# A change to a kernel

A Trainium2 kernel in raw Bass. Each change is traced through the code before it is run; then its result is given, and at the end why.

## The inputs

From the reference program:

~~~python
D_MODEL = 1024
BATCH = 1
SEQ = 256
DEPTH = 1
D_MIX = 2 * D_MODEL
ATTN_WIDTH = D_MIX // 2
SB_HEAD_DIM = 64
SB_HEADS = ATTN_WIDTH // SB_HEAD_DIM
SB_BLOCK = 128
SSD_WIDTH = D_MIX - ATTN_WIDTH
SSD_HEAD_DIM = 64
SSD_HEADS = SSD_WIDTH // SSD_HEAD_DIM
SSD_GROUPS = 2
SSD_STATE = 128
SSD_CONV_K = 4
SSD_CHUNK = 128
SSD_CONV_CH = SSD_WIDTH + 2 * SSD_GROUPS * SSD_STATE
IN_SPLITS = (ATTN_WIDTH, ATTN_WIDTH, ATTN_WIDTH, SSD_WIDTH, SSD_WIDTH,
             SSD_GROUPS * SSD_STATE, SSD_GROUPS * SSD_STATE, SSD_HEADS)
D_IN = sum(IN_SPLITS)
MEM_LEN = 256
XA_HEADS = 4
XA_HEAD_DIM = D_MODEL // XA_HEADS
D_FF = 2816
EPS = 1e-6
ATTN_HEADS = 8
ATTN_KV_HEADS = 2
ATTN_GROUP = ATTN_HEADS // ATTN_KV_HEADS
ATTN_HEAD_DIM = 64
ATTN_WIDTH_2 = ATTN_HEADS * ATTN_HEAD_DIM
KV_WIDTH = ATTN_KV_HEADS * ATTN_HEAD_DIM
WINDOW = 128
ATTN_BLOCK = 128
HGRN_HEADS = 4
HGRN_DK = 128
HGRN_DV = 128
HGRN_WIDTH = HGRN_HEADS * HGRN_DK
HGRN_V_WIDTH = HGRN_HEADS * HGRN_DV
def setup_inputs(seed=0):
    out = dict(first_inputs(seed))
    for name, value in second_inputs(seed + 1).items():
        if name != "x":
            out[name + "_2"] = value
    return out
def setup_inputs(seed=0):
    import zlib
    import numpy as np
    out = dict(_drawn_inputs(seed))
    spreads = {}
    factors = {'ffn1_pre_g': 2.783,
     'ffn1_post_g': 3.715,
     'conv_b': 3.043,
     'ssd_norm_g': 3.923,
     'attn_norm_g': 4.078,
     'mix_post_g': 3.105,
     'xa_pre_g': 3.593,
     'xa_post_g': 3.559,
     'ffn2_pre_g': 4.792,
     'ffn2_post_g': 16.88,
     'norm_mix_g_2': 5.718,
     'attn_sinks_2': 109.515,
     'hgrn_lb_logits_2': 8.0,
     'hgrn_norm_g_2': 8.0,
     'norm_ffn_g_2': 31.904,
     'norm_final_g_2': 23.091}
    for name, (base, spread) in spreads.items():
        noise = np.random.default_rng([zlib.crc32(name.encode()), seed]).standard_normal(out[name].shape)
        drawn = base * np.exp(spread * noise) if base else spread * noise
        out[name] = __import__('jax').numpy.asarray(drawn.astype(out[name].dtype))
    for name, factor in factors.items():
        out[name] = (out[name] * factor).astype(out[name].dtype)
    return out
~~~

## The kernel

This version passes the check below. Parts that the changes do not touch are left out, as marked.

~~~python
import collections
import math
from contextlib import ExitStack
import concourse.bass as bass
from concourse import mybir
F32 = mybir.dt.float32
U32 = mybir.dt.uint32
I32 = mybir.dt.int32
F32R = mybir.dt.float32r
ALU = mybir.AluOpType
ACT = mybir.ActivationFunctionType
AX = mybir.AxisListType
P = 128
D = 1024
# ... lines 15 to 29 left out
        self.engine, self.own, self.n, self.met, self.named = engine, own, 0, {}, {}
    def wait_ge(self, sem, value):
        if self.met.get(sem, 0) < value:
            self.met[sem] = value
            self.engine.wait_ge(sem, value)
# ... lines 35 to 38 left out
    def nth(self, name, k):
        return self.named[name][k - 1] if k > 0 else 0
def build(nc, A, out):
    with ExitStack() as ctx:
        body(nc, ctx, A, out)
def weight_plan(A):
    plan, first = [], {}
    def cols(name, w, a, n, kt=8):
        first.setdefault(name, len(plan))
# ... lines 48 to 54 left out
    def rows(name, w, j0, n):
        first.setdefault(name, len(plan))
# ... lines 57 to 65 left out
    ffn("ffn1", A["ffn1_w_gu"][0], A["ffn1_w_down"][0])
    cols("w_in", A["w_in"][0], 0, 2048)
    blocks(A["w_in"][0], 2048, 2048)
    cols("w_in", A["w_in"][0], 4096, 1536)
    first["mem"] = len(plan)
    plan.append(A["mem"][0].rearrange("(h p) d -> p h d", p=P))
    kv, wo = A["xa_wkv"][0], A["w_out"][0]
# ... lines 73 to 78 left out
    cols("wq", A["xa_wq"][0], 0, 1024)
    rows("wo", A["xa_wo"][0], 0, 8)
    ffn("ffn2", A["ffn2_w_gu"][0], A["ffn2_w_down"][0])
    w2 = A["w_in_2"][0]
    first["w_in_2"] = len(plan)
# ... lines 84 to 89 left out
    rows("w_out_2", A["w_out_2"][0], 0, 2)
    cols("w_in_2", w2, 4608, 256)
    cols("proj", A["w_attn_proj_2"][0], 0, 1024, 4)
    cols("proj", A["w_hgrn_proj_2"][0], 0, 1024, 4)
    rows("w_out_2_rest", A["w_out_2"][0], 2, 6)
    cols("peer_q", A["w_peer_q_2"][0], 0, 2048)
    return plan, first
def body(nc, ctx, A, out):
    S = Signals(nc, ctx)
    pe, act, dve = Lane(nc.tensor, S["tensor"]), Lane(nc.scalar, S["scalar"]), Lane(nc.vector, S["vector"])
    pool, sp = Lane(nc.gpsimd, None), Lane(nc.sync, None)
    plan, first = weight_plan(A)
    both_tables = nc.dram_tensor("both_tables", (16384, 2 * D), F32, kind="Internal").ap()
# ... lines 103 to 106 left out
    H = sb("H", [P, 2, D])
    XN = sb("XN", [P, 2, D])
    JA = sb("JA", [P, D])
    GB = sb("GB", [P, 2, D])
    PG = sb("PG", [P, 160])
    cst = sb("cst", [P, 8, P])
    small = sb("small", [P, 512])
# ... lines 114 to 124 left out
    GS = sb("GS", [P, 20, D])
# ... lines 126 to 169 left out
    scr = [[sm(8) for _ in range(4)] for _ in range(2)]
# ... lines 171 to 177 left out
    qT, kT, Z = ar(0, 8, 256), ar(2048, 8, 256), ar(4096, 2, D)
# ... lines 179 to 182 left out
    xc, xn, bn = ar(6144, 12, 256), ar(9216, 2, D), ar(11264, 256)
    xraw = [ar(11520 + 259 * i, 259) for i in range(3)]
    V = Y = XN
# ... lines 186 to 190 left out
    M0 = RAW[:, first["mem"] % NRAW, :].rearrange("p (h d) -> p h d", h=2)
    cb = ar(13322, 4, P)
    Mb = [ar(2048 + 512 * i, 4, P) for i in range(2)]
    xw, st = JA[:, :], ar(1024, D)
# ... lines 195 to 215 left out
    xn2 = (JA[:, :], ar(0, D))
# ... lines 217 to 219 left out
    at = [10752]
    def a2(*shape):
        at[0] += math.prod(shape)
        return ar(at[0] - math.prod(shape), *shape)
    def a2u(n):
        at[0] += n
        return AU[:, at[0] - n:at[0]]
    iot = a2(16)
    ioti = a2u(16).bitcast(I32)
    un = [dict(V=a2(2, 16), I=a2u(32), IF=a2(2, 16), best=a2(16), pos=a2u(16), pp=a2u(32), pf=a2(2, 16),
               sel=a2(2, 16), idx=a2u(16), e=a2(16), s=a2(1), r=a2(1), nb=a2(1), a=a2(16), g=a2(16), w=a2(16))
          for _ in range(3)]
    cand = [a2(256), a2(256)]
    oh = a2(2, 16, 16)
    diag = [a2(P) for _ in range(8)]
    spots = [GS[:, 2 * i:2 * i + 2, :].rearrange("p a b -> p (a b)") for i in range(6)]
    spots.append(ar(4608, 2 * D))
    OVER_W3 = len(spots) - 1
    EARLY = len(spots)
    assert at[0] <= 14604
    SCALES = {"ffn1": 0, "mix": 1, "ffn2": 2, "mix2": 3}
    NORM = {n: i for i, n in enumerate(("ffn1_pre", "ffn1_post", "mix_pre", "mem", "ssd", "ssd1", "mix_post", "xa_pre",
                                        "xa_post", "ffn2_pre", "ffn2_post", "mix2_pre", "peer", "final"))}
    PRE = {"xa": 0}
    POST = {"ffn1": 0, "mix": 1, "xa": 2, "ffn2": 3}
    TURN = {"ffn1": 0, "mix": 1, "mem": 2, "xa": 3, "ffn2": 4, "mix2": 5, "peer": 6}
    ACC = {"ffn1": 0, "w_out": 11, "wo": 19, "ffn2": 23}
    ACC_END = {"ffn1": 11, "mix": 19, "xa": 23, "ffn2": 34}
    MEM = first["mem"]
    PQ = first["peer_q"]
    NSPLIT = PQ - 1
    def load_of(k):
        return k if k < MEM else k + 1
    WBUF = [(WH[:, i, :], WL[:, i, :]) for i in range(NCONV)]
    WBUF += [tuple(YY[:, a:a + 8, :].rearrange("p a b -> p (a b)") for a in (b, b + 8)) for b in (16, 0)]
    W2 = [first["w_out_2"] - 1] + [first["w_out_2_rest"] - 1 + i for i in range(3)]
    WBUF += [(W3[:, 0:2048], W3[:, 2048:4096])]
    buf_of = {W2[0]: 2, W2[3]: 3, W2[1]: 4}
    in_turn = [k for k in range(NSPLIT) if k not in buf_of]
    buf_of.update({k: i % NCONV for i, k in enumerate(in_turn)})
    def before_in_buf(k):
        return next((j for j in range(k - 1, -1, -1) if buf_of[j] == buf_of[k]), None)
    QW = [RAW[:, (PQ + i) % NRAW, :] for i in range(4)]
    QW += [GS[:, a + 2 * buf_of[k]:a + 2 * buf_of[k] + 2, :].rearrange("p a n -> p (a n)")
           for k in in_turn[-2:] for a in (12, 16)]
    spots += QW
    DVE_HI = range(first["w_in"] + 13, first["w_in"] + 19)
    gone = {}
# ... lines 268 to 277 stand in the diff
        SCHEDULE += [("items", range(j, t)), ("tile", (i, 0)), ("items", range(t, t + 2)), ("tile", (i, 1)),
                     ("items", range(t + 2, t + 4)), ("evict", i), ("items", range(t + 4, t + 5)), ("scores", i),
# ... lines 280 to 288 stand in the diff
    slot, slot_free, pe_no, unit_done = {}, {}, {}, {}
    fills, left, ring = [0] * len(spots), {s: OPEN[s][1] for s in OPEN}, collections.deque()
    for row in range(256):
        ring.extendleft(sorted((s for s in OPEN if OPEN[s][0] == row), key=lambda s: (OPEN[s][1][1], s), reverse=True))
# ... lines 293 to 299 stand in the diff
            unit_done[row // 16] = (row + 1) // 2
    FINISH = {150: 0, 154: 1, 171: 2, 170: 3}
    CHOOSE = {max(1, 16 * m - 23): m for m in range(1, 16)}
    GATES = {max(5, 16 * m - 18): m for m in range(1, 16)}
    raw_n, raw_at = [0] * NRAW, []
    for n, src in enumerate(plan):
        raw_n[n % NRAW] += 64 if type(src) is tuple else 16
        raw_at.append(raw_n[n % NRAW])
    def both(f, i, r, up):
        return 4 * (NFF * f + i) + 2 * up + r + 1
    def pe_program():
        freed = [(S["const"], 0)] * 8
        taken = [0]
        def ring(*banks):
            n = [0]
            def nxt():
                n[0] += 1
                return banks[(n[0] - 1) % len(banks)]
            return nxt
        ball, b47, b03, b45 = ring(*range(8)), ring(4, 5, 6, 7), ring(0, 1, 2, 3), ring(5, 4)
        zb, yb, b67 = ring(0, 1, 2, 3), ring(6, 7), ring(6, 7)
        def mm(out_, lhsT, rhs, start, stop=True):
            return nc.tensor.matmul(out_, lhsT, rhs, start=start, stop=stop, skip_group_check=True)
        def mm3(out_, w, x, start, stop):
            mm(out_, w[0], x[0], start, False)
            mm(out_, w[0], x[1], False, False)
            return mm(out_, w[1], x[0], False, stop)
        def mm2(b, w, c, start, stop):
# ... lines 328 to 333 left out
        def wait_warm(b, n):
            pe.wait_ge(*freed[b])
            pe.wait_ge(S["const"], 13)
            for _ in range(n):
# ... lines 338 to 394 left out
        def accumulate(name, jp, total, x, at, ready, n):
# ... lines 396 to 401 left out
            for half in range(2):
                for jj in range(2):
                    for nb in range(2):
                        ins = mm3x(bank[2 * half + nb], wcols(w, jj, nb * 512, 512), xtok(x, at + jj, half),
                                   jp == 0 and jj == 0, jp == total - 1 and jj == 1)
                ins.then_inc(pe.own, pe.mark("acc"))
        def turn(src, name, ready, n, banks):
            q = TURN[name]
            for pr in range(4):
                i = at_bank["turn", q, pr] = banks()
# ... lines 412 to 421 left out
        def turn_x():
            for pr in range(4):
                i = at_bank["turn", 0, pr] = ball()
# ... lines 425 to 432 left out
        def turn_raw(name, post, banks):
            q = TURN[name]
            ii = [banks() for _ in range(4)]
            for half in range(2):
                for pr in range(4):
                    pe.wait_ge(S["post" if pr > 1 else "post_left"], 2 * post + half + 1)
                    at_bank["turn", q, pr] = ii[pr]
# ... lines 440 to 446 left out
                if half == 0:
                    for _ in range(4):
# ... lines 449 to 451 left out
        def row_scale(name, b):
            at_bank["rb", name] = b
            pe.wait_ge(*freed[b])
            pe.wait_ge(S["rstd"], 2 * NORM[name + "_pre"] + 2)
# ... lines 456 to 510 left out
        for _ in product(tile2, 4, nt, ball, "win", 4, lambda j: (S["k_out"], j + 1)):
            pass
        for _ in wide(2, nt, ball, "win", 8, lambda j: (S["v_out"], j + 1)):
# ... lines 514 to 521 left out
        def at_values(h):
# ... lines 523 to 527 left out
            mm(bank[6][o:o + 64, 0:256], V[:, 0, 64 * h:64 * h + 64], at_[i][:, 0:256], True)
            mm(bank[6][o:o + 64, 128:256], V[:, 1, 64 * h:64 * h + 64], at_[i][:, 256:384], False).then_inc(pe.own, pe.mark("att_pv"))
# ... lines 530 to 571 left out
        turn(M0, "mem", "mn", 2, zb)
        i = at_bank["dt"]
        pe.wait_ge(S["dt_heads"], 1)
        for half in range(2):
# ... lines 576 to 578 left out
        def kv(n, banks):
            for _ in product(tile2 if n < 4 else nat2, 1, TURN["mem"], banks, "kv_mm", n, lambda j: (S["kv_out"], n + 1)):
# ... lines 581 to 686 left out
        turn(XN, "xa", "xn", 2 * PRE["xa"] + 2, b03)
        for _ in product(tile2, 4, TURN["xa"], b03, "xq_mm", 0, lambda j: (S["xq"], j + 1)):
            pass
        for half in range(2):
# ... lines 691 to 703 left out
        for half in range(2):
# ... lines 705 to 738 left out
        for _ in product(tile2, 2, nt, ball, "win2", 0, lambda j: (S["aq"], j + 1)):
# ... lines 740 to 746 left out
        for half in range(2):
# ... lines 748 to 773 left out
        for _ in wide(1, nt, ball, "win2", 3, lambda j: (S["f_sig"], j + 1)):
            pass
        for _ in wide(1, nt, ball, "win2", 5, lambda j: (S["hv"], j + 1)):
            pass
        for _ in product(tile2, 2, nt, ball, "win2", 7, lambda j: (S["hq"], j + 1)):
            pass
        for _ in product(tile2, 2, nt, ball, "win2", 9, lambda j: (S["hg"], j + 1)):
# ... lines 781 to 810 left out
        for half in range(2):
# ... lines 812 to 845 left out
        for _ in product(tile2, 1, nt, b67, "win2", 11, lambda j: (S["ga"], 1)):
            pass
        for half in range(2):
# ... lines 849 to 920 left out
        def out_half(half, jp, end, parts=((0, 0), (0, 1), (1, 0), (1, 1))):
            w = operand(W2[jp], 2)
            for jj, nb in parts:
                first = jp == 2 and jj == 0
                if first:
                    pe.wait_ge(*freed[2 * half + nb])
                ins = mm3x(bank[2 * half + nb], wcols(w, jj, nb * 512, 512), xtok(NT, 2 * jp + jj, half),
                           first, end and jj == 1)
# ... lines 929 to 962 left out
        def scores(i, halves, banks):
            b = at_bank["psc", i, halves[0]] = banks()
            pe.wait_ge(*freed[b])
            pe.wait_ge(S["pq"], SCORED[i, halves[0]] + 1)
# ... lines 967 to 972 left out
            ins.then_inc(pe.own, pe.mark("psc_mm"))
            freed[b] = (S["psc"], SCORED[i, halves[0]] + 1)
# ... lines 975 to 977 left out
        def first_query(i, half, w, banks):
# ... lines 979 to 985 left out
            ins.then_inc(pe.own, pe.mark("pq_mm"))
            freed[b] = (S["pq"], SCORED[i, half] + 1)
        def leading_query(w):
            for r in range(2):
# ... lines 990 to 993 left out
                ins.then_inc(pe.own, pe.mark("pq_mm" if r else "pq_first"))
                freed[r] = (S["pq"], r + 1)
            pe.wait_ge(S["keysT"], 4)
            for r in range(2):
# ... lines 998 to 1002 left out
                ins.then_inc(pe.own, pe.mark("psc_mm" if r else "psc_first"))
                freed[4 + r] = (S["psc"], r + 1)
            out_half(1, 2, False, ((1, 1),))
        def query():
            b01 = ring(0, 1)
            pe.wait_ge(S["xn"], 4)
            w0 = query_w(0)
            leading_query(w0)
            out_half(1, 1, False)
            out_half(1, 0, False)
            add_h1()
            out_half(1, 3, True)
            w1 = query_w(1)
            first_query(1, 0, w1, b01)
            scores(1, (0,), b01)
            turn_half(1)
        asked = {}
        def query_tile(i, r):
            if r == 0:
                asked[i] = query_w(i), b03()
                at_bank["pq", i, 0] = asked[i][1]
                pe.wait_ge(*freed[asked[i][1]])
            w, b = asked[i]
            for c in range(8):
                pe.wait_ge(S["xf_act"], 2)
                pe.wait_ge(S["xf_dve"], 2)
                ins = mm(bank[b][:, r * 256:r * 256 + 256], w[:, c, r * 128:r * 128 + 128], XF[:, c, :], c == 0, c == 7)
            if r == 1:
                ins.then_inc(pe.own, pe.mark("pq_mm"))
                freed[b] = (S["pq"], SCORED[i, 0] + 1)
# ... lines 1033 to 1039 stand in the diff
                for i in (4 + 2 * half, 5 + 2 * half):
                    pe.wait_ge(*freed[i])
                if half:
                    pe.wait_ge(S["dot"], 64)
            pe.wait_ge(S["diag"], nd // 2 + 1)
            pe.wait_ge(S["gather%d" % s], v)
            for nb in range(1 if j - LAG in SHARED else 0, 2):
                ins = mm(bank[4 + 2 * half + nb], diag[nd % 8], spots[s][:, D + nb * 512:D + nb * 512 + 512], lead,
                         j - LAG in (127, 255 if nb else SHARED[0] - 1))
            if nd % 2:
                ins.then_inc(pe.own, pe.mark("v_mm"))
        for what, n in SCHEDULE:
            if what == "query":
                query()
            if what == "tile":
                query_tile(*n)
            if what == "first":
                first_query(n, 1, query_w(n), b03)
            if what == "score_first":
                scores(n, (1,), b03)
            if what == "scores":
                scores(n, (0, 1), b03)
            if what == "items":
                for j in n:
                    item(j)
    def raw_view(n):
        kt = 8 if type(plan[n]) is tuple else plan[n].shape[1]
        return RAW[:, n % NRAW, :].rearrange("p (k n) -> p k n", k=kt), kt
    def conv(x, k, kt):
        return WBUF[buf_of[k]][x].rearrange("p (k n) -> p k n", k=kt)
    def act_program():
        cursor = [0]
        def hi():
# ... lines 1073 to 1084 left out
        def square(name, half, src, to, sem, n, junk=JA):
            q = 2 * NORM[name] + half
# ... lines 1087 to 1096 left out
        def turn(name, gain, pairs=range(4)):
            q = TURN[name]
            for pr in pairs:
                b = bank[at_bank["turn", q, pr]]
# ... lines 1101 to 1157 left out
        nc.scalar.dma_start(H[:, 1, :], A["x"][0, P:2 * P, :]).then_inc(S["x1"], 16)
        for name, n in GAINS:
            nc.scalar.dma_start(AR[col[name]:col[name] + n, 2048:2176],
                                A[name][0].rearrange("(c p) -> c p", p=P)).then_inc(
                                    S["gains" if col[name] else "gain0"], 16)
        nc.scalar.dma_start(AR[0:48, 2176:2304], A["conv_w"][0].rearrange("k (c p) -> (k c) p", p=P)).then_inc(S["gains"], 16)
        turn("ffn1", "ffn1_pre_g", (0, 1))
# ... lines 1165 to 1168 left out
        turn("ffn1", "ffn1_pre_g", (2, 3))
        for v, name, n in ((dtb, "dt_bias", 16), (alog, "a_log", 16), (dsk, "d_skip", 16), (sink, "attn_sinks_2", 8)):
            nc.scalar.dma_start(v, A[name][0].unsqueeze(0).broadcast_to([P, n])).then_inc(S["head_rows"], 16)
        nc.scalar.dma_start(LB[:, :, :], A["hgrn_lb_logits_2"].unsqueeze(0).broadcast_to([P, 2, 512])).then_inc(S["head_rows"], 16)
        ffn(0)
        postnorm("ffn1")
        nc.scalar.dma_start(wdt, A["w_in"][0].rearrange("(c p) n -> p c n", p=P)[:, :, 5632:5648]).then_inc(S["wdt"], 16)
        turn("mix", "mix_pre_g")
# ... lines 1177 to 1180 left out
        act.wait_ge(S["rstd"], 2 * NORM["mix_pre"] + 2)
# ... lines 1182 to 1218 left out
        for j in range(6):
            if j in (2, 3, 4):
                hi()
            if j == 5:
                for half in range(2):
                    square("mem", half, M0[:, half, :], ssm[:, half:half + 1], S["raw%d" % (MEM % NRAW)], raw_at[MEM])
                for half in range(2):
                    act.wait_ge(S["rstd"], 2 * NORM["mem"] + half + 1)
# ... lines 1227 to 1234 left out
        turn("mem", "mem_g")
# ... lines 1236 to 1244 left out
        nc.scalar.activation(sqb, bank[7][:, 0:256], ACT.Sqrt, scale=1.0 / D, bias=eps_c).then_inc(S["rb_sqrt"], 1)
# ... lines 1246 to 1308 left out
        for _ in range(3):
# ... lines 1310 to 1315 left out
        turn("xa", "xa_pre_g")
# ... lines 1317 to 1322 left out
        for half in range(2):
# ... lines 1324 to 1338 left out
        for _ in range(2):
            hi()
        postnorm("xa")
        turn("ffn2", "ffn2_pre_g")
        ffn(1)
        postnorm("ffn2")
        turn("mix2", "norm_mix_g_2")
        nc.scalar.dma_start(keys, A["peer_keys_2"][0].rearrange("a h n d -> n (a h) d")).then_inc(S["keys"], 16)
# ... lines 1347 to 1359 left out
        act.wait_ge(S["rstd"], 2 * NORM["mix2_pre"] + 2)
        for half in range(2):
# ... lines 1362 to 1365 left out
        for j in range(2):
            hi()
            mx, sm_, _, es = scr[j]
# ... lines 1369 to 1379 left out
        for half in range(2):
# ... lines 1381 to 1399 left out
        for half in range(2):
# ... lines 1401 to 1412 left out
                act.wait_ge(S["kinv"], 2)
            nc.scalar.activation((ga if j < 4 else gh)[:, 2 * (j % 4):2 * (j % 4) + 2, :], two(bank[at_bank["win2", 11 + j]]),
                                 ACT.Sigmoid).then_inc(S["ga" if j < 4 else "gh"], 1)
        for jp in range(2):
            act.wait_ge(pe.own, pe.nth("across", 7))
            nc.scalar.activation(JA[:, 512 * jp:512 * jp + 512], bank[4 + jp], ACT.Square).then_inc(S["ob_sq"], 1)
        hi()
        for jp in range(2):
            act.wait_ge(pe.own, pe.nth("ob_sum", jp + 1))
            act.wait_ge(pe.own, pe.nth("a_mm", 2))
            nc.scalar.activation(rb[jp], two(bank[2 + jp]), ACT.Ln, scale=1.0 / 128, bias=eps_c).then_inc(S["ob_ln"], 1)
        for jp in range(2):
            act.wait_ge(S["ob_ln"], jp + 1)
            nc.scalar.activation(rb[jp], rb[jp], ACT.Exp, scale=-0.5).then_inc(act.own, act.mark("rb"))
        for jp in range(2):
            act.wait_ge(S["yh_f"], jp + 1)
            nc.scalar.activation(yh[0][:, 2 * jp:2 * jp + 2, :], rb[jp], ACT.Copy).then_inc(act.own, act.mark("yh_hi"))
            hi()
        for p in range(4):
            if p:
                hi()
            act.wait_ge(S["mg"], p + 1)
            nc.scalar.activation(XH[:, 2 * p:2 * p + 2, :], mt[p % 2], ACT.Copy).then_inc(act.own, act.mark("mg_hi"))
        def turn_half(half):
# ... lines 1437 to 1444 stand in the diff
                                 two(bank[at_bank["pq", i, half]][:, 0:256]), ACT.Copy).then_inc(S["pq"], 1)
        def first_scores(i, half):
            act.wait_ge(pe.own, pe.nth("psc_mm", SCORED[i, half]))
            nc.scalar.activation(SC[half][:, head_rows(i), :],
                                 two(bank[at_bank["psc", i, half]][:, half * 256:half * 256 + 256]),
                                 ACT.Copy, scale=rs[:, half:half + 1]).then_inc(S["psc"], 1)
        def squares(half):
            square("peer", half, H[:, half, :], ssq[:, half:half + 1], S["h2"], 2 * half + 2, pair[3 - half])
        turn_half(0)
        squares(0)
        def xn_out(half):
            act.wait_ge(*(S["psc"], 11) if half else (S["mg"], 2))
            act.wait_ge(S["xn"], half + 4)
            act.wait_ge(S["rstd"], 2 * NORM["peer"] + half + 1)
            nc.scalar.activation(xn_ps[half], xn2[half], ACT.Copy, scale=rs[:, half:half + 1]).then_inc(
                act.own, act.mark("xn_out"))
        xn_out(0)
        def query():
            for r in range(2):
                act.wait_ge(pe.own, pe.nth("pq_mm" if r else "pq_first", 1))
                nc.scalar.activation(qp[:, r, 0:128], bank[r][:, 0:128], ACT.Copy).then_inc(S["pq"], 1)
            for r in range(2):
                act.wait_ge(pe.own, pe.nth("psc_mm" if r else "psc_first", 1))
                nc.scalar.activation(SC[0][:, 14 + r, :], bank[4 + r][:, 0:128], ACT.Copy, scale=rs[:, 0:1]).then_inc(S["psc"], 1)
            act.wait_ge(pe.own, pe.nth("out1", 4))
            nc.scalar.activation(H[:, 1, :], pair[1], ACT.Copy).then_inc(S["h2"], 2)
            squares(1)
            gates(0)
            first_query(1, 0)
            first_scores(1, 0)
            turn_half(1)
# ... lines 1476 to 1482 stand in the diff
            b = bank[at_bank["psc", i, 0]]
            act.wait_ge(S["rstd"], 2 * NORM["peer"] + 2)
            nc.scalar.activation(SC[0][:, head_rows(i), :], two(b[:, 0:256]), ACT.Copy, scale=rs[:, 0:1])
            nc.scalar.activation(SC[1][:, head_rows(i), :], two(b[:, 256:512]), ACT.Copy,
                                 scale=rs[:, 1:2]).then_inc(S["psc"], 1)
        def gates(n):
            x = un[n % 3]
            act.wait_ge(S["best"], n + 1)
            nc.scalar.activation(x["nb"], x["best"][:, 0:1], ACT.Copy, scale=-1.0).then_inc(act.own, act.mark())
            act.wait_ge(act.own, act.n)
            nc.scalar.activation(x["e"], x["best"], ACT.Exp, bias=x["nb"], accum_out=x["s"]).then_inc(act.own, act.mark("gate_e"))
        def finish(h):
            if h == 0:
                square("final", 0, H[:, 0, :], ssq[:, 0:1], S["out_sum"], 1)
                return
            act.wait_ge(act.own, act.nth("ssq", 2 * NORM["final"] + 1))
            for q in range(2):
                act.wait_ge(*(S["out_sum"], 2) if q else (S["v_add"], len(SHARED)))
                nc.scalar.activation(JA[:, 512 * q:512 * q + 512], H[:, 1, 512 * q:512 * q + 512], ACT.Square,
                                     accum_out=scr[0][0][:, q:q + 1]).then_inc(act.own, act.mark("ssq" if q else "ssq_left"))
            act.wait_ge(S["rstd"], 2 * NORM["final"] + 2)
            act.wait_ge(S["out_sum"], 3)
            nc.scalar.activation(H[:, 1, 512:1024], GB[:, 0, 512:1024], ACT.Copy,
                                 scale=rs[:, 1:2]).then_inc(act.own, act.mark("out_right"))
            act.wait_ge(act.own, act.nth("out_right", 1))
            nc.scalar.dma_start(out[0, P:2 * P, 512:1024], H[:, 1, 512:1024]).then_inc(S["out"], 16)
        def item(j):
            n, kk = j // 16, j % 16
            if on_pe(j) and j % 2 == 0:
                m, mk = (j - LAG) // 16, (j - LAG) % 16
                nd = pe_no[j - LAG]
                act.wait_ge(S["w"], BATCHES * m + mk // LAG + 1)
                act.wait_ge(pe.own, pe.nth("v_mm", nd // 2 - 3))
                for r in range(2):
                    ins = nc.scalar.activation(diag[(nd + r) % 8], ident, ACT.Copy, scale=un[m % 3]["w"][:, mk + r:mk + r + 1])
                ins.then_inc(S["diag"], 1)
            if j in GATES:
                gates(GATES[j])
            if j == 100:
                xn_out(1)
            if j in FINISH and FINISH[j] == 0:
                finish(0)
            if j < 256 and kk % LAG == LAG - 1:
                v = slice(kk - LAG + 1, kk + 1)
                act.wait_ge(S["dot"], (j + 1) // 2)
                nc.scalar.activation(un[n % 3]["g"][:, v], un[n % 3]["a"][:, v], ACT.Gelu).then_inc(act.own, act.mark("gelu"))
        for what, n in SCHEDULE:
            if what == "query":
                query()
            if what == "evict":
                evict(n)
            if what == "evict_first":
                first_query(n, 1)
            if what == "keep_first":
                first_scores(n, 1)
            if what == "keep":
                keep(n)
            if what == "items":
                for j in n:
                    item(j)
        finish(1)
    def dve_program():
        cursor = [0]
        def lo():
            k = cursor[0]
            cursor[0] += 1
            n = load_of(k)
            v, kt = raw_view(n)
            if k in DVE_HI:
                dve.wait_ge(S["raw%d" % (n % NRAW)], raw_at[n])
                dve.wait_ge(pe.own, pe.nth(*gone[before_in_buf(k)]))
                nc.vector.tensor_copy(conv(0, k, kt), v).then_inc(dve.own, dve.mark())
                dve.wait_ge(dve.own, dve.n)
            else:
                if k in W2[2:]:
                    dve.wait_ge(S["w2_hi"], W2.index(k) - 1)
                else:
                    dve.wait_ge(act.own, act.nth("hi", k + 1 - (len(DVE_HI) if k >= DVE_HI.stop else 0)))
            nc.vector.tensor_tensor(conv(1, k, kt), v, conv(0, k, kt).bitcast(F32), ALU.subtract).then_inc(S["lo"], 1)
        def mean_sq(name, half, ms, ss, n, coef=1.0):
            dve.wait_ge(act.own, act.nth("ssq", 2 * NORM[name] + half + 1))
            nc.vector.tensor_scalar(ms, ss, 1.0 / (n * coef * coef), EPS / (coef * coef), ALU.mult,
                                    ALU.add).then_inc(dve.own, dve.mark("msq"))
        def prenorm(name):
            for half in range(2):
                mean_sq(name + "_pre", half, msq[:, half:half + 1], ssq[:, half:half + 1], D)
                dve.wait_ge(S["rstd"], 2 * NORM[name + "_pre"] + half + 1)
                nc.vector.tensor_scalar(XN[:, half, :], H[:, half, :], rs[:, half:half + 1], None,
                                        ALU.mult).then_inc(S["xn"], 1)
        def scales(name, coef):
            for half in range(2):
                mean_sq(name + "_pre", half, msq[:, half:half + 1], ssq[:, half:half + 1], D)
# ... lines 1575 to 1581 left out
        def postnorm(name, row, coef):
            for half in range(2):
                if name.startswith("ffn"):
                    dve.wait_ge(act.own, act.nth("ssq", 2 * NORM[name + "_post"] + half + 1))
                    nc.vector.tensor_scalar(msq[:, half:half + 1], ssq[:, half:half + 1], 1.0 / (D * coef * coef),
                                            pre_eps[:, half:half + 1], ALU.mult, ALU.add).then_inc(dve.own, dve.mark("msq"))
                else:
                    mean_sq(name + "_post", half, msq[:, half:half + 1], ssq[:, half:half + 1], D, coef)
                dve.wait_ge(S["row%d" % (row % 2)], 16 * (row // 2 + 1))
                nc.vector.tensor_tensor(XN[:, half, :], pair[half], GB[:, row % 2, :], ALU.mult).then_inc(S["post_g"], 1)
                dve.wait_ge(S["rstd"], 2 * NORM[name + "_post"] + half + 1)
# ... lines 1593 to 1597 left out
        def turn(name, gain, pairs=range(4)):
# ... lines 1599 to 1601 left out
            for pr in pairs:
                b = bank[at_bank["turn", q, pr]]
# ... lines 1604 to 1685 left out
        turn("ffn1", "ffn1_pre_g", (0, 1))
# ... lines 1687 to 1691 left out
        turn("ffn1", "ffn1_pre_g", (2, 3))
        ffn(0)
        postnorm("ffn1", 0, 0.5)
        turn("mix", "mix_pre_g")
# ... lines 1696 to 1714 left out
        for j in range(4):
            lo()
            if j % 2:
                for half in range(2):
                    dve.wait_ge(pe.own, pe.nth("win", 8 + j + 1) if half else pe.nth("win_half", 1 + j // 2))
                    nc.vector.tensor_scalar(V[:, half, 256 * j - 256:256 * j + 256], bank[at_bank["win", 7 + j + half]],
# ... lines 1721 to 1734 left out
        for j in range(6):
            if j < 5:
                lo()
            else:
                for half in range(2):
                    mean_sq("mem", half, msm[:, half:half + 1], ssm[:, half:half + 1], D)
# ... lines 1741 to 1759 left out
        turn("mem", "mem_g")
        dve.wait_ge(pe.own, pe.nth("dt_t", 1))
        dve.wait_ge(S["head_rows"], 80)
        dve.wait_ge(S["rstd"], 2 * NORM["mix_pre"] + 2)
        for half in range(2):
# ... lines 1765 to 1836 left out
        def scale_y(i):
            c, g = i // 2, i % 2
            Yv = Y[:, c, g * 512:g * 512 + 512]
            dve.wait_ge(S["rstd"], 2 * NORM["ssd"] + i + 1)
# ... lines 1841 to 1869 left out
        for _ in range(3):
# ... lines 1871 to 1875 left out
        turn("xa", "xa_pre_g")
        for j in range(4):
            lo()
        for half in range(2):
# ... lines 1880 to 1885 left out
        for half in range(2):
            _, sm_, rc, _ = scr[half]
# ... lines 1888 to 1903 left out
        for _ in range(2):
            lo()
        postnorm("xa", 2, 1.0)
        turn("ffn2", "ffn2_pre_g")
        ffn(1)
        postnorm("ffn2", 3, 0.5)
        turn("mix2", "norm_mix_g_2")
# ... lines 1911 to 1920 left out
        dve.wait_ge(S["rstd"], 2 * NORM["mix2_pre"] + 2)
        b = bank[at_bank["win2", 2]]
        nc.vector.tensor_tensor(ak, b[:, 0:256], RB["mix2"], ALU.mult)
        for half in range(2):
# ... lines 1925 to 1947 left out
        def row_max(half):
            mx, _, _, es = scr[half]
# ... lines 1950 to 1957 left out
        def divide(half):
            _, sm_, rc, es = scr[half]
# ... lines 1960 to 2002 left out
        for half in range(2):
# ... lines 2004 to 2081 left out
        mean_sq("peer", 0, msq[:, 0:1], ssq[:, 0:1], D)
# ... lines 2083 to 2092 left out
        def choose_first():
            x, c, k = un[0], cand[0], (SC[0][:, 14, :], SC[0][:, 15, :])
            I = two(x["I"])
            for a in range(2):
                dve.wait_ge(S["psc"], a + 1)
                nc.vector.max(x["V"][:, a, 0:8], k[a])
                nc.vector.drain()
                nc.vector.max_index(I[:, a, 0:8], x["V"][:, a, 0:8], k[a])
            nc.vector.drain()
            nc.vector.tensor_copy(x["IF"][:, :, 0:8], I[:, :, 0:8])
            nc.vector.tensor_tensor(c[:, 0:64].rearrange("p (a b) -> p a b", a=8),
                                    x["V"][:, 0, 0:8].unsqueeze(2).broadcast_to([P, 8, 8]),
                                    x["V"][:, 1, 0:8].unsqueeze(1).broadcast_to([P, 8, 8]), ALU.add)
# ... lines 2106 to 2112 left out
            for a in range(2):
                nc.vector.match_replace(k[a], x["V"][:, a, 0:8], k[a], -3.0e38)
                nc.vector.drain()
                nc.vector.max(x["V"][:, a, 8:16], k[a])
                nc.vector.drain()
                nc.vector.max_index(I[:, a, 8:16], x["V"][:, a, 8:16], k[a])
# ... lines 2119 to 2135 left out
        def sums(x, c):
            return nc.vector.tensor_tensor(c.rearrange("p (a b) -> p a b", a=16),
                                           x["V"][:, 0, :].unsqueeze(2).broadcast_to([P, 16, 16]),
                                           x["V"][:, 1, :].unsqueeze(1).broadcast_to([P, 16, 16]), ALU.add)
        def places(x, v, bits, m):
# ... lines 2141 to 2154 left out
            nc.vector.scalar_tensor_tensor(out=x["idx"][:, v], in0=x["sel"][:, 0, v], scalar=128.0, in1=x["sel"][:, 1, v],
                                           op0=ALU.mult, op1=ALU.add).then_inc(dve.own, dve.mark("idx"))
        def choose(n):
            half, head = n // 8, n % 8
            x, c = un[n % 3], cand[n % 2]
            dve.wait_ge(S["psc"], SCORED[head, half] + 1)
            for a in range(2):
                top16(SC[half][:, 14 - 2 * head + a, :], x["V"][:, a, :], x["I"][:, 16 * a:16 * a + 16])
# ... lines 2163 to 2189 left out
            nc.vector.scalar_tensor_tensor(out=x["idx"], in0=x["sel"][:, 0, :], scalar=128.0, in1=x["sel"][:, 1, :],
                                           op0=ALU.mult, op1=ALU.add).then_inc(dve.own, dve.mark("idx"))
# ... lines 2192 to 2197 left out
        def finish_last():
# ... lines 2199 to 2206 left out
            nc.vector.tensor_scalar(msq[:, 1:2], scr[0][0][:, 0:1], 1.0 / D, EPS, ALU.mult,
                                    ALU.add).then_inc(dve.own, dve.mark())
            dve.wait_ge(dve.own, dve.n)
            dve.wait_ge(act.own, act.nth("ssq", 2 * NORM["final"] + 2))
            nc.vector.scalar_tensor_tensor(out=msq[:, 1:2], in0=scr[0][0][:, 1:2], scalar=1.0 / D, in1=msq[:, 1:2],
                                           op0=ALU.mult, op1=ALU.add).then_inc(dve.own, dve.mark("msq"))
            dve.wait_ge(S["rstd"], 2 * NORM["final"] + 2)
            dve.wait_ge(S["gained"], 1)
            nc.vector.tensor_scalar(H[:, 1, 0:512], GB[:, 0, 0:512], rs[:, 1:2], None, ALU.mult).then_inc(S["out_n"], 1)
        def finish(h, stage):
            if stage == 0:
                dve.wait_ge(pe.own, pe.nth("v_mm", unit_done[8 * h + 7]))
                dve.wait_ge(S["h2"], 2 * h + 2)
                nc.vector.tensor_tensor(H[:, h, :], pair[2 + h], H[:, h, :], ALU.add).then_inc(S["out_sum"], 1)
            if stage == 1:
                mean_sq("final", h, msq[:, h:h + 1], ssq[:, h:h + 1], D)
            if stage == 3:
                dve.wait_ge(S["rstd"], 2 * NORM["final"] + h + 1)
                dve.wait_ge(S["row1"], 48)
                nc.vector.scalar_tensor_tensor(out=H[:, h, :], in0=H[:, h, :], scalar=rs[:, h:h + 1], in1=GB[:, 1, :],
                                               op0=ALU.mult, op1=ALU.mult).then_inc(S["out_n"], 1)
        nxt = [iter(())]
        def item(j):
            n, kk = j // 16, j % 16
            x = un[n % 3]
# ... lines 2232 to 2238 stand in the diff
                                                     x["a"][:, kk:kk + 1])
                if j % 2:
# ... lines 2241 to 2247 stand in the diff
                if j - LAG == SHARED[2]:
                    dve.wait_ge(dve.own, dve.nth("left_sum", 1))
                nc.vector.scalar_tensor_tensor(out=H[:, 1, 0:512], in0=spots[s][:, D:D + 512], scalar=un[m % 3]["w"][:, mk:mk + 1],
                                               in1=H[:, 1, 0:512], op0=ALU.mult, op1=ALU.add).then_inc(S["v_add"], 1)
                if j - LAG == SHARED[1]:
                    left_sum()
            next(nxt[0], None)
            if kk == 12 and n + 1 < 16:
                dve.wait_ge(act.own, act.nth("gate_e", n + 2))
                nc.vector.reciprocal(un[(n + 1) % 3]["r"], un[(n + 1) % 3]["s"])
                nc.vector.drain()
            if j in FINISH:
                finish(0, FINISH[j])
            if j < 256 and kk % LAG == LAG - 1:
                g = kk // LAG
                v = slice(LAG * g, LAG * g + LAG)
                dve.wait_ge(act.own, act.nth("gelu", BATCHES * n + g + 1))
                nc.vector.scalar_tensor_tensor(out=x["w"][:, v], in0=x["e"][:, v], scalar=x["r"], in1=x["g"][:, v],
                                               op0=ALU.mult, op1=ALU.mult).then_inc(S["w"], 1)
        for what, n in SCHEDULE:
            if what == "query" and n == 0:
                for step, _ in enumerate(choose_first()):
                    if step == 2:
                        mean_sq("peer", 1, msq[:, 1:2], ssq[:, 1:2], D)
                        dve.wait_ge(S["h2"], 4)
                        nc.vector.tensor_tensor(xn2[1], H[:, 1, :], GB[:, 0, :], ALU.mult).then_inc(S["xn"], 1)
            if what == "turn":
                turn_half(n)
            if what == "items":
# ... lines 2277 to 2279 left out
    def pool_program():
# ... lines 2281 to 2283 left out
        def rstd(name, half, dst, src):
            pool.wait_ge(S["const"], 15)
            pool.wait_ge(dve.own, dve.nth("msq", 2 * NORM[name] + half + 1))
            nc.gpsimd.tensor_tensor(dst, src, half_c[:, 0:1], ALU.pow).then_inc(S["rstd"], 1)
        def norm(name):
            for half in range(2):
                rstd(name, half, rs[:, half:half + 1], msq[:, half:half + 1])
# ... lines 2291 to 2326 left out
        for half in range(2):
            rstd("mem", half, rsm[:, half:half + 1], msm[:, half:half + 1])
# ... lines 2329 to 2335 left out
        for i in range(4):
            rstd("ssd", i, rs2[:, i:i + 1], ms2[:, i:i + 1])
# ... lines 2338 to 2346 left out
        pool.wait_ge(S["mask"], 3)
        select(ng, 128, [[-1, 256]], 1, ALU.is_ge, BIG).then_inc(S["mask"], 1)
        pool.wait_ge(S["mask"], 4)
        select(ng, 0, [[1, 256]], -1, ALU.is_gt, BIG).then_inc(S["mask"], 1)
        norm("ffn2_post")
        norm("mix2_pre")
        pool.wait_ge(S["hq"], 2)
        for jp in range(2):
            v = hq[:, 2 * jp:2 * jp + 2, :]
            pool.wait_ge(S["eb"], jp + 1)
            nc.gpsimd.tensor_tensor(v, v, eb[:, 2 * jp:2 * jp + 2, :], ALU.mult).then_inc(S["qd"], 1)
        pool.wait_ge(S["kn"], 2)
        for half in range(2):
            pool.wait_ge(S["kd_e"], half + 1)
            nc.gpsimd.tensor_tensor(kd[:, half, :], kd[:, half, :], kn[:, half, :], ALU.mult).then_inc(S["kd"], 1)
        pool.wait_ge(S["ya"], 2)
        nc.gpsimd.memset(aT, 0.0).then_inc(S["aT_0"], 1)
        rstd("peer", 0, rs[:, 0:1], msq[:, 0:1])
        nc.gpsimd.iota(ioti, pattern=[[1, 16]], base=0, channel_multiplier=0).then_inc(S["iota"], 1)
        pool.wait_ge(S["iota"], 1)
        nc.gpsimd.tensor_copy(iot, ioti).then_inc(S["iota"], 1)
        for what, n in SCHEDULE:
            if what != "items":
                continue
# ... lines 2371 to 2377 stand in the diff
                    else:
# ... lines 2379 to 2387 stand in the diff
        pool.wait_ge(S["v_add"], len(SHARED))
        pool.wait_ge(S["row1"], 48)
        nc.gpsimd.tensor_tensor(GB[:, 0, 0:512], H[:, 1, 0:512], GB[:, 1, 0:512], ALU.mult).then_inc(S["gained"], 1)
        rstd("final", 1, rs[:, 1:2], msq[:, 1:2])
    def sp_program():
        nc.sync.dma_start(H[:, 0, :], A["x"][0, 0:P, :]).then_inc(S["x0"], 16)
        def load(n):
            s, src = n % NRAW, plan[n]
            if n >= PQ + 4:
                i = n - PQ
                sp.wait_ge(pe.own, pe.nth(*gone[in_turn[-2 if i < 6 else -1]]))
                sp.wait_ge(S["raw%d" % s], raw_at[n - NRAW])
                nc.sync.dma_start(QW[i].rearrange("p (c n) -> p c n", c=8), src).then_inc(S["raw%d" % s], 16)
                return
            if n == MEM + NRAW:
                sp.wait_ge(S["turned"], 4 * TURN["mem"] + 4)
            elif n >= NRAW:
                sp.wait_ge(S["lo"], (n if n <= MEM + NRAW else n - 1) - NRAW + 1)
            if type(src) is tuple:
                v = RAW[:, s, :].rearrange("p (k r q n) -> p k r q n", k=8, r=2, q=2)
                for r in range(2):
                    for q in range(2):
                        nc.sync.dma_start(v[:, :, r, q, :], src[q][:, :, 64 * r:64 * r + 64]).then_inc(S["raw%d" % s], 16)
                return
            v, _ = raw_view(n)
            nc.sync.dma_start(v, src).then_inc(S["raw%d" % s], 16)
        def copy(i):
            a, rows = i // 2 * ROWS_PER_COPY, ROWS_PER_COPY
            src = A["peer_v_2" if i % 2 else "peer_u_2"][0]
            nc.sync.dma_start(both_tables[a:a + rows, D * (i % 2):D * (i % 2) + D], src[a:a + rows, :]).then_inc(S["both_tables"], 16)
        def row_gain(i):
            src = A[ROWS[i]] if ROWS[i] == "norm_final_g_2" else A[ROWS[i]][0]
            nc.sync.dma_start(GB[:, i % 2, :], src.unsqueeze(0).broadcast_to([P, D])).then_inc(S["row%d" % (i % 2)], 16)
# ... lines 2421 to 2451 left out
_INS = ['x', 'mem', 'ffn1_pre_g', 'ffn1_w_gu', 'ffn1_w_down', 'ffn1_post_g', 'mix_pre_g', 'w_in', 'conv_w',
# ... lines 2453 to 2455 left out
        'w_hgrn_proj_2', 'w_out_2', 'norm_ffn_g_2', 'w_peer_q_2', 'peer_keys_2', 'peer_u_2', 'peer_v_2',
        'norm_final_g_2']
def kernel(**inputs):
# ... lines 2459 to 2469 left out
    o = nc.dram_tensor("out_0_dram", (1, T, D), _mybir.dt.float32, kind="ExternalOutput").ap()
# ... lines 2471 to 2473 left out
~~~

## The check

Each version is built for the chip and then run in the instruction-level simulator with its race detector on. The run must end, and the outputs must be finite and agree with the reference within bounds. A version can fail by a data race, a semaphore race, a deadlock, NaN or inf, wrong values, a read of memory that it has not written, or a refusal by the build. The simulator fills memory that was never written with NaN and refuses most reads of bytes that still belong to an earlier tile.

## Change 1, to the kernel above

~~~diff
--- before.py
+++ after.py
@@ -268,10 +268,10 @@
     at_bank = {}
     LAG = 2
     BATCHES = 16 // LAG
-    SCHEDULE = [("query", 0), ("tile", (2, 0)), ("tile", (2, 1)), ("items", range(0, 1)), ("turn", 1), ("items", range(1, 4)),
-                ("evict", 2), ("first", 0), ("scores", 2), ("items", range(4, 6)), ("keep", 2), ("evict_first", 0),
-                ("first", 1), ("items", range(6, 8)), ("evict_first", 1), ("items", range(8, 10)), ("score_first", 0),
-                ("score_first", 1), ("items", range(10, 11)), ("keep_first", 0), ("keep_first", 1)]
+    SCHEDULE = [("query", 0), ("first", 0), ("first", 1), ("items", range(0, 1)), ("turn", 1), ("items", range(1, 2)),
+                ("evict_first", 0), ("evict_first", 1), ("items", range(2, 4)), ("tile", (2, 0)), ("items", range(4, 6)),
+                ("score_first", 0), ("tile", (2, 1)), ("keep_first", 0), ("items", range(6, 8)), ("score_first", 1),
+                ("evict", 2), ("keep_first", 1), ("items", range(8, 9)), ("scores", 2), ("keep", 2), ("items", range(9, 11))]
     j = 11
     for i in range(3, 8):
         t = 12 + 11 * (i - 3)
@@ -280,9 +280,10 @@
                      ("items", range(t + 5, t + 7)), ("keep", i)]
         j = t + 7
     SCHEDULE += [("items", range(j, 256 + LAG))]
-    SCORED = {(i, half): (1 + i + 3 * half if i < 2 else 3 if i == 2 else i + 3) for i in range(8) for half in range(2)}
+    SCORED = {(i, half): (1 + i + 2 * half if i < 2 else i + 3) for i in range(8) for half in range(2)}
     OPEN = {s: (0, ("out1", 3 if s in (2, 3) else 2 if s == OVER_W3 else 4)) for s in range(EARLY)}
-    OPEN.update({EARLY + i: (j, ("pq_mm", SCORED[i, 1])) for i, j in enumerate((8, 10, 7, 18, 28, 39, 50, 61))})
+    OPEN.update({EARLY + i: (j, ("pq_mm", SCORED[i, 1])) for i, j in enumerate((7, 8, 14, 29, 40, 51, 62, 73))})
+    APART = range(248, 256)
     SHARED = range(248, 256)
     def on_pe(j):
         return j >= LAG
@@ -293,7 +294,10 @@
         s = ring[0]
         ring.rotate(-1)
         fills[s] += 16
-        slot[row], slot_free[row] = (s, fills[s]), left[s]
+        slot["U", row], slot_free[row] = (s, fills[s]), left[s]
+        if row in APART:
+            fills[s] += 16
+        slot["V", row] = s, fills[s]
         pe_no[row] = row
         left[s] = ("v_mm", (row + 2) // 2)
         if row % 16 == 15:
@@ -1033,7 +1037,7 @@
         def item(j):
             if not on_pe(j):
                 return
-            s, v = slot[j - LAG]
+            s, v = slot["V", j - LAG]
             half, nd = (j - LAG) // 128, pe_no[j - LAG]
             lead = (j - LAG) % 128 == 0
             if lead:
@@ -1437,8 +1441,6 @@
             act.wait_ge(pe.own, pe.nth("tr_half", 2 * half + 1))
             nc.scalar.activation(XF[:, 0:4, half * 128:half * 128 + 128], four(bank[at_bank["turn_half", half, 0]]),
                                  ACT.Copy).then_inc(S["xf_act"], 1)
-            if half and i == 0:
-                act.wait_ge(pe.own, pe.nth("psc_mm", SCORED[2, 0]))
         def first_query(i, half):
             act.wait_ge(pe.own, pe.nth("pq_mm", SCORED[i, half]))
             nc.scalar.activation(qp[:, 2 * i:2 * i + 2, half * 128:half * 128 + 128],
@@ -1476,7 +1478,7 @@
         def evict(i):
             a = 2 * (i % 2)
             act.wait_ge(pe.own, pe.nth("pq_mm", SCORED[i, 0]))
-            act.wait_ge(pe.own, pe.nth("psc_mm", SCORED[i - 2, 0 if i == 2 else 1]))
+            act.wait_ge(pe.own, pe.nth("psc_mm", SCORED[i - 2, 1]))
             nc.scalar.activation(qp[:, a:a + 2, :], two(bank[at_bank["pq", i, 0]]), ACT.Copy).then_inc(S["pq"], 1)
         def keep(i):
             act.wait_ge(pe.own, pe.nth("psc_mm", SCORED[i, 0]))
@@ -2232,7 +2234,7 @@
             if j in CHOOSE:
                 nxt[0] = choose(CHOOSE[j])
             if j < 256:
-                s, v = slot[j]
+                s, v = slot["U", j]
                 dve.wait_ge(S["gather%d" % s], v)
                 dve.wait_ge(act.own, act.nth("xn_out", n // 8 + 1))
                 ins = nc.vector.tensor_tensor_reduce(spots[s][:, 0:D], spots[s][:, 0:D], xn_ps[n // 8], 1.0, 0.0, ALU.mult, ALU.add,
@@ -2241,7 +2243,7 @@
                     ins.then_inc(S["dot"], 1)
             if j - LAG in SHARED:
                 m, mk = (j - LAG) // 16, (j - LAG) % 16
-                s, v = slot[j - LAG]
+                s, v = slot["V", j - LAG]
                 dve.wait_ge(S["gather%d" % s], v)
                 dve.wait_ge(S["w"], BATCHES * m + mk // LAG + 1)
                 dve.wait_ge(S["v_add"], j - LAG - SHARED[0])
@@ -2371,7 +2373,7 @@
             for j in n:
                 if j < 256:
                     m = j // 16
-                    s, _ = slot[j]
+                    s, _ = slot["U", j]
                     who, k = slot_free[j]
                     if who in pe.named:
                         pool.wait_ge(pe.own, pe.nth(who, k))
@@ -2379,9 +2381,17 @@
                         pool.wait_ge(S[who], k)
                     pool.wait_ge(dve.own, dve.nth("idx", m + 2 if j > 7 else 1))
                     pool.wait_ge(S["both_tables"], 16 * COPIES)
-                    nc.gpsimd.indirect_dma_start(spots[s], None, both_tables, bass.IndirectOffsetOnAxis(
-                        un[m % 3]["idx"][:, j % 16:j % 16 + 1], 0)).then_inc(S["gather%d" % s], 16)
-                if j == LAG - 1:
+                    at = bass.IndirectOffsetOnAxis(un[m % 3]["idx"][:, j % 16:j % 16 + 1], 0)
+                    if j in APART:
+                        nc.gpsimd.indirect_dma_start(spots[s][:, 0:D], None, A["peer_u_2"][0], at).then_inc(S["gather%d" % s], 16)
+                    else:
+                        nc.gpsimd.indirect_dma_start(spots[s], None, both_tables, at).then_inc(S["gather%d" % s], 16)
+                if j == APART[-1]:
+                    for row in APART:
+                        s, _ = slot["V", row]
+                        nc.gpsimd.indirect_dma_start(spots[s][:, D:2 * D], None, A["peer_v_2"][0], bass.IndirectOffsetOnAxis(
+                            un[row // 16 % 3]["idx"][:, row % 16:row % 16 + 1], 0)).then_inc(S["gather%d" % s], 16)
+                if j == 4:
                     rstd("peer", 1, rs[:, 1:2], msq[:, 1:2])
                 if j in FINISH and FINISH[j] == 2:
                     rstd("final", 0, rs[:, 0:1], msq[:, 0:1])
~~~

### Trace

1. The diff, hunk by hunk.
 - `SCHEDULE` head: `first 0/1`, the `turn 1`, `tile 2`, `score_first`, `keep_first`, `evict 2`, `scores 2` and `keep 2` are reordered around items 0 to 10.
 - `SCORED`, `OPEN`, `APART`: the ordinals of `pq_mm`/`psc_mm`, the rows at which QW spots open, and rows 248 to 255 split.
 - Ring: `slot["U", row]` and `slot["V", row]`, with 16 more fills for APART rows on `gather%d`.
 - PE and DVE items read the new keys.
 - ACT `turn_half` loses a wait on `psc_mm`; `evict` waits on `SCORED[i - 2, 1]`.
 - Pool: U rows come from `peer_u_2` and V rows from `peer_v_2` as separate DMAs; `rstd("peer", 1)` moves from j=1 to j=4.

2. Do the new ordinals match issue order? PE `pq_mm`: leading 1, `first_query(1,0)` 2, `first 0` 3, `first 1` 4, tile 2 gives 5. `SCORED` gives (0,0)=1, (1,0)=2, (0,1)=3, (1,1)=4, 2→5, 3→6, 7→10. `psc_mm` runs leading 1, 2, score_first 3 and 4, `scores 2` 5. ACT `S["pq"]` runs 2, 3, evict_first 4 and 5, evict 2 gives 6, each equal to `SCORED + 1`. `S["psc"]` runs 2, 3, 4, 5, 6 and ends at 11, which is the value `xn_out(1)` asks. The ordinals agree.

3. Is `qp` overwritten early? `first_query(0,1)` writes `qp[0:2,128:256]` and the leading scores read columns 0:128. `evict(2)` writes `qp[0:2,:]` after `psc_mm` 3, the last reader for head 0. `evict(3)` writes `qp[2:4]` after 4. The removed wait stood in `turn_half(half)`, which has no parameter `i`; the value it took lies in unseen scope. With the old schedule a live wait there would have held ACT inside `query()` before `evict 2`, so it was not in force.

4. Can the new head deadlock? PE `first 0` needs half 1 of XF, hence DVE `turn 1`, after DVE item 0. Item 0 needs gather row 0 (`out1`, `idx` 1) and `xn_out` 1, all from `query` or earlier. ACT `evict_first 0` stands after ACT item 1, which needs `dot` 1 from DVE item 1. ACT `evict 2` needs `pq_mm` 5 and `psc_mm` 3; PE issues `score_first 0` and `tile (2,1)` before items 6 and 7. DVE `choose(2)` at j=9 needs `psc` 6, from `keep 2` before ACT item 9. PE item 8 needs `diag` 4, from ACT item 8 after `w` 4, set by DVE item 7. No cycle appears.

5. Banks on the `b03` ring: X, X+1 for the firsts, X+2 tile 2, X+3 `score_first 0`, X again for `score_first 1` behind `(pq, 4)`, X+1 for `scores 2` behind `(pq, 5)`. Both are raised earlier on ACT. The inner lines of `first_query` are left out.

6. QW spots: row 7 waits `pq_mm` 3 after the last read of weights 0; row 8 waits 4; row 14 waits 5. Row 9 returns to the spot of row 0 behind `v_mm` 1, marked by PE item 3. These close.

7. Is `rs[:, 1:2]` ready for `keep_first 0`? `first_scores(0,1)` waits only on `psc_mm` and uses `scale=rs[:, half:half + 1]`. Formerly `keep(2)` came first with `act.wait_ge(S["rstd"], 2 * NORM["peer"] + 2)`; now it comes after. ACT item 5 waits `dot` 3, so DVE item 5, so the gather of row 5, which Pool issues after the `rstd` of j=4. The only link is Pool program order from the `pow` to a later DMA. The Trainium skill's GPSIMD page says consecutive Pool instructions do not form a barrier between cores. This is a possible data race; whether it counts depends on when the later DMA instruction is held to begin. The value itself has long been written in any ordinary timing.

8. APART rows: 15 spots, so rows 248 to 255 use eight different ones. For row 248, with F its fill before, U brings `gather s` to F+16 and V to F+32. DVE item 248 waits `slot["U", 248]`, F+16. PE and DVE item 250 wait F+32.

9. What holds the V gather back until the U gather has landed? At j=255 Pool waits `slot_free[255]` and `idx`, and `both_tables` is long met. The spot's former row is 240, so `slot_free[255]` is `v_mm` 121, marked by PE item 243. That needs nothing from U of row 248. Then `for row in APART:` issues the V DMAs with no `pool.wait_ge(S["gather%d" % s], ...)`. For row 255 the U gather is issued in the same iteration, seven V DMAs ahead of its own V.

10. So U and V of one row can be in flight together on one semaphore, while DVE waits for the middle value. The skill's DMA page says such a wait can pass on the second DMA's early engine completions, and that one queue does not order completions. The code itself guards the like case on one SP queue: the late QW loads go to a different destination, yet do `sp.wait_ge(S["raw%d" % s], raw_at[n - NRAW])` before incrementing again. No such line exists here. The DVE wait for F+16 can be met by V's increment: a semaphore race.

11. Remaining checks. U writes `[:, 0:D]` and V `[:, D:2*D]`, both 1024 wide, matching the tables' rows; DVE's in-place product stays in the U half. V follows the U issue, which already waited for the old row's `v_mm`. The index tile `un[15 % 3]` has no later owner. `at` is a local of `pool_program`. No DVE or PE result is awaited by the V loop, so the tail does not deadlock.

12. Weighing. The U/V semaphore sharing is unordered on every schedule that reaches row 248, and no printed line closes it. The `rs` read is met earlier in the run but has a chain through Pool order, so it is the weaker fault. The forecast is a semaphore race on `gather%d` in the last eight rows, with a data race on `rs[:, 1:2]` as the main alternative.

Verdict before the run: it fails with a semaphore race (chance of passing: 19 in 100).

### Result

The version failed with a data race.

~~~text
RaceCondition: Single-core race (core 0)
READ(small) without proper synchronization with prior op WRITE(small) which is Pool instruction #99, but this READ is only synchronized with Pool instructions through #93.
Prior Instruction I-12664 :  PL TensorTensor wait:S[vector]>=108 out=[dt.float32@small_set+59:[[512, 128], [1, 1]]] in=[dt.float32@small_set+61:[[512, 128], [1, 1]], dt.float32@small_set+62:[[512, 128], [1, 1]]] op=AluOpType.pow  update:S[rstd]++1
Current Instruction I-8460 : ACT Activation wait:S[tensor]>=433 out=[dt.float32@AR_set+8448:[[14604, 128], [1, 256]]] in=[dt.float32@ps_set+1792:[[4096, 128], [1, 256]], 0, dt.float32@small_set+59:[[512, 128], [1, 1]], 0] func=ActivationFunctionType.Copy  update:S[psc]++1
~~~

## Trying a fix

Step 7 found it: `keep_first 0` reads `rs[:, 1:2]` (small_set+59), bound to Pool only through #93, while the `pow` is #99. `first_scores` must wait for its own half's `rstd`. Steps 9 and 10 show a second missing wait: the V gathers need their U count first.

~~~diff
--- before.py
+++ after.py
@@ -1448,4 +1448,5 @@
         def first_scores(i, half):
             act.wait_ge(pe.own, pe.nth("psc_mm", SCORED[i, half]))
+            act.wait_ge(S["rstd"], 2 * NORM["peer"] + half + 1)
             nc.scalar.activation(SC[half][:, head_rows(i), :],
                                  two(bank[at_bank["psc", i, half]][:, half * 256:half * 256 + 256]),
@@ -2389,5 +2390,6 @@
                 if j == APART[-1]:
                     for row in APART:
-                        s, _ = slot["V", row]
+                        s, v = slot["V", row]
+                        pool.wait_ge(S["gather%d" % s], v - 16)
                         nc.gpsimd.indirect_dma_start(spots[s][:, D:2 * D], None, A["peer_v_2"][0], bass.IndirectOffsetOnAxis(
                             un[row // 16 % 3]["idx"][:, row % 16:row % 16 + 1], 0)).then_inc(S["gather%d" % s], 16)
~~~

The `rstd` wait orders the `pow` before the read. Pool reaches it at j=4 after gathers that need only `out1`, `idx` 1 and the `msq` from `choose_first`, so no cycle forms. Waiting for `v - 16` puts each V increment after the U increments that DVE counts, and no U gather depends on a V gather. A hidden fault in the reordered head, whose inner lines are partly left out, remains the main risk. Chance of passing: 77 in 100.

The patched version passed the check.

The run confirms that the patched version passes; it was not run on a chip. It cures both missing orders, but no run tested the V-gather hunk alone. That hunk gives up the overlap of a row's U and V gathers; separate V semaphores would keep it. The forecast's "gathers that need only `out1`, `idx` 1 and the `msq`" is false: the gathers also wait for `both_tables`, and `rstd` needs the `msq`, not they.

## Why change 1 failed

A read of another engine's result must be ordered after that write's own completion. The race check did not take the completion of a later gather as completion of an earlier Pool `pow`.

Before the change, `keep(2)` ran first on ACT. Its `act.wait_ge(S["rstd"], 2 * NORM["peer"] + 2)` protected the `first_scores(n, 1)` reads behind it.

For a chip, the Trainium skill's GPSIMD page says that program order is no completion barrier between Q7 cores. The long gather path makes a stale read improbable; this was not run, so the harm is unclear.

The trace in hindsight. Step 7 found the reported pair, then discounted it: "The value itself has long been written in any ordinary timing." A race check asks for an ordering, not for likely timing.

Step 12 then ranked the shared `gather%d` semaphore first as "unordered on every schedule". Its ground for calling the `rs` read "the weaker fault", the chain through Pool order, does not hold, since that order does not complete the `pow`. The missing `rstd` wait is just as independent of timing, and its read stands before item 6, far ahead of row 248.

The U/V finding of steps 8 to 10 recounts correctly: 15 spots, row 240 before 255, `v_mm` 121. An increment that a wait did not count is safe when it is ordered after the wait or after the increments that the wait counted; the V increment was ordered after neither. Whether the checker would reject it was not shown, since the failing run stopped earlier. The patched version closes it with `pool.wait_ge(S["gather%d" % s], v - 16)`, which orders each V increment after the U increments that DVE counts.

To carry over. When a schedule is reordered, list the waits inside each moved entry and check that every reader which relied on one still follows it on its engine, or is ordered after the same write in another way. A later Pool DMA's semaphore should not be taken as completion of an earlier Pool compute write, unless the DMA was issued after a wait for that write's completion or an explicit drain of Pool behind that write.
